# A change to a kernel

A Trainium2 kernel in Tile. Each change is traced through the code before it is run; then its result is given, and at the end why.

## The inputs

From the reference program:

~~~python
D_MODEL = 1024
BATCH = 1
SEQ = 512
DEPTH = 1
N_MIXERS = 4
CHUNK = 64
CONV_K = 5
PLE_DIM = 256
GDN_QK_HEADS = 8
GDN_V_HEADS = 16
GDN_HEAD_DIM = 128
GDN_KEY_WIDTH = GDN_QK_HEADS * GDN_HEAD_DIM
GDN_VAL_WIDTH = GDN_V_HEADS * GDN_HEAD_DIM
GDN_CONV_CH = 2 * GDN_KEY_WIDTH + GDN_VAL_WIDTH
GDN_IN = GDN_CONV_CH + GDN_VAL_WIDTH + 4 * GDN_V_HEADS
M2_D_INNER = 2 * D_MODEL
M2_HEAD_DIM = 64
M2_HEADS = M2_D_INNER // M2_HEAD_DIM
M2_GROUPS = 4
M2_HEADS_PER_GROUP = M2_HEADS // M2_GROUPS
M2_STATE = 128
M2_CONV_CH = M2_D_INNER + 2 * M2_GROUPS * M2_STATE
M2_IN = M2_D_INNER + M2_CONV_CH + 2 * M2_HEADS
HG_EXPAND = 128
HG_HEADS = D_MODEL // HG_EXPAND
HG_WIDTH = HG_HEADS * HG_EXPAND
HG_IN = 5 * HG_WIDTH
GLA_HEADS = 4
GLA_KEY_WIDTH = D_MODEL // 2
GLA_VAL_WIDTH = D_MODEL
GLA_K = GLA_KEY_WIDTH // GLA_HEADS
GLA_V = GLA_VAL_WIDTH // GLA_HEADS
GLA_GATE_RANK = 16
GLA_GATE_TEMP = 16.0
GLA_IN = 2 * GLA_KEY_WIDTH + 2 * GLA_VAL_WIDTH + 2 * GLA_GATE_RANK
~~~

The reference program's inputs, by name, type and shape:

~~~text
x: float32 [1, 512, 1024]
p: float32 [1, 1, 512, 256]
gdn_w_in: float32 [1, 1024, 6208]
gdn_conv_w: float32 [1, 5, 4096]
gdn_a_log: float32 [1, 2, 16]
gdn_dt_bias: float32 [1, 2, 16]
gdn_norm_w: float32 [1, 128]
gdn_w_out: float32 [1, 2048, 1024]
m2_w_in: float32 [0, 1024, 5184]
m2_conv_w: float32 [0, 5, 3072]
m2_conv_b: float32 [0, 3072]
m2_a_log: float32 [0, 2, 32]
m2_dt_bias: float32 [0, 2, 32]
m2_d: float32 [0, 32]
m2_norm_w: float32 [0, 2048]
m2_w_out: float32 [0, 2048, 1024]
hg_w_in: float32 [0, 1024, 5120]
hg_lb_logits: float32 [1, 1024]
hg_norm_w: float32 [0, 128]
hg_w_out: float32 [0, 1024, 1024]
gla_w_in: float32 [0, 1024, 3104]
gla_w_gk: float32 [0, 2, 16, 512]
gla_b_gk: float32 [0, 2, 512]
gla_norm_w: float32 [0, 256]
gla_w_out: float32 [0, 1024, 1024]
ln_g: float32 [1, 2, 1024]
ln_b: float32 [1, 2, 1024]
moe_w_group: float32 [1, 1024, 4]
moe_b_group: float32 [1, 4]
moe_w_router: float32 [1, 1024, 32]
moe_b_router: float32 [1, 32]
moe_w_gate: float32 [1, 4, 8, 1024, 256]
moe_w_up: float32 [1, 4, 8, 1024, 256]
moe_w_down: float32 [1, 4, 8, 256, 1024]
pe_w_gate: float32 [1, 1024, 1024]
pe_w_proj: float32 [1, 256, 1024]
~~~

## The kernel

This version passes the check below. Parts that the changes do not touch are left out, as marked.

~~~python
from contextlib import ExitStack
import concourse.bass as bass
import concourse.tile as tile
from concourse import mybir
from concourse._compat import with_exitstack
F32 = mybir.dt.float32
F32R = mybir.dt.float32r
BF16 = mybir.dt.bfloat16
I32 = mybir.dt.int32
AF = mybir.ActivationFunctionType
OP = mybir.AluOpType
AX = mybir.AxisListType
PSUM = bass.MemoryType.PSUM
P = 128
S = 512
D = 1024
KT = 8
NC_ = 4
NH = 16
NP = 8
ALPHA = 2.0 ** 0.25
# ... lines 22 to 45 stand in the diff
    V, A, G, T = nc.vector, nc.scalar, nc.gpsimd, nc.tensor
    consts = ctx.enter_context(tc.tile_pool(name="consts", bufs=1, side="left"))
    psum = ctx.enter_context(tc.tile_pool(name="psum", bufs=2, space=PSUM))
    def PT(shape, tag):
        return psum.tile(shape, F32, name=tag, bufs=1 if tag in ("pmisc", "ps3") else 2)
    ENG = mybir.EngineType
    tl, tr = ExitStack(), ExitStack()
    cst = consts.tile([P, 6, P], F32, name="cst")
    nc.sync.dma_start(cst, a["cst"])
    ident, UI, US, LI, LS, ones = (cst[:, i, :] for i in range(6))
# ... lines 56 to 66 stand in the diff
    big = tl.enter_context(tc.tile_pool(name="big", bufs=1, side="left"))
    wp = tl.enter_context(tc.tile_pool(name="wp", bufs=4, side="left"))
    hd = tr.enter_context(tc.tile_pool(name="hd", bufs=4, side="right"))
    wk = tr.enter_context(tc.tile_pool(name="wk", bufs=2, side="right"))
    dramp = ctx.enter_context(tc.tile_pool(name="dramp", bufs=1, space=bass.MemoryType.DRAM))
    ab_pool = tl.enter_context(tc.tile_pool(name="ab_pool", bufs=2, side="left"))
    sol = tl.enter_context(tc.tile_pool(name="sol", bufs=1, side="left"))
    xr2 = [ab_pool.tile([P, 4, S], F32, name="E") for _ in range(2)]
    xh = big.tile([P, KT, S], F32R, name="xh")
    xl = big.tile([P, KT, S], F32R, name="xl")
    wab = wp.tile([P, KT, 64], F32, name="wr", bufs=2)
    nc.sync.dma_start(wab, a["w_ab"])
    pab = psum.tile([P, NC_, 64], F32, name="pmisc", bufs=1)
    for kt in range(KT):
        xr = xr2[kt // 4][:, kt % 4]
        nc.sync.dma_start(xr, a["xT"][:, kt, :])
        A.activation(xh[:, kt], xr, AF.Copy)
        V.tensor_tensor(xl[:, kt], xr, xh[:, kt].bitcast(F32), op=OP.subtract)
        for c in range(NC_):
            T.matmul(pab[:, c, :], xr[:, c * P:(c + 1) * P], wab[:, kt, :],
                     start=(kt == 0 and c == 0), stop=(kt == KT - 1), skip_group_check=True)
    sm = tr.enter_context(tc.tile_pool(name="sm", bufs=1, side="right"))
    def sq(n, shape=(P, NC_, 32)):
        return sm.tile(list(shape), F32, name=n)
# ... lines 91 to 93 left out
    A.activation(beta, pab[:, :, 32:64], AF.Exp, scale=-1.0)
    V.tensor_scalar(beta, beta, 1.0, None, op0=OP.add)
    V.reciprocal(beta, beta)
    tmp4 = wk.tile([P, 4, NC_, 32], F32, name="zs")
    e1, u1, d1, m1 = (tmp4[:, i] for i in range(4))
    A.activation(e1, ax, AF.Abs)
    A.activation(e1, e1, AF.Exp, scale=-1.0)
    V.tensor_scalar(u1, e1, 1.0, None, op0=OP.add)
# ... lines 102 to 104 left out
    V.tensor_scalar(m1, d1, 0.0, None, op0=OP.is_equal)
    V.tensor_add(d1, d1, m1)
    V.reciprocal(d1, d1)
# ... lines 108 to 110 left out
    V.tensor_scalar(ax, ax, 0.0, None, op0=OP.max)
# ... lines 112 to 119 left out
    pg = psum.tile([P, 3, NC_, 32], F32, name="pmisc", bufs=1)
    for d in range(2):
        r = g.rearrange("p c (d h) -> p d c h", d=2)[:, d]
        for i, m in enumerate(((UI, LI), (LS, US), (ones, ones))):
# ... lines 124 to 129 left out
    ptg = psum.tile([32, NC_, P], F32, name="pmisc", bufs=1)
    for c in range(NC_):
        T.transpose(ptg[:, c], gc[:, c], ident)
    gcT = wk.tile([32, NC_, P], F32, name="zs")
# ... lines 134 to 148 left out
    for q in range(4):
        s = slice(32 * q, 32 * q + 32)
        V.tensor_copy(negb[s, 0], negm[s, q // 2, s])
    nq2 = sq("nq2", (P, NC_, NP))
    nk2 = sq("nk2", (P, NC_, NP))
    rk2 = sq("rk2", (P, NC_, NP))
    nk = sq("nk", (P, NC_, NP))
# ... lines 156 to 167 stand in the diff
            wr = wp.tile([P, 4, P], F32, name="wr", bufs=2)
            nc.sync.dma_start(wr, src[:, k0:k0 + 4])
            wh = wp.tile([P, 4, P], F32R, name="wh", bufs=BW)
# ... lines 171 to 198 stand in the diff
        for c in range(NC_):
            T.transpose(pt[:, c], kcm[p][:, c * P:(c + 1) * P], ident)
        ktm[p] = hd.tile([P, NC_, P], F32, name="ktm", bufs=BK)
        A.activation(ktm[p], pt, AF.Copy)
        scr = wk.tile([P, P], F32, name="scr")
        for c in range(NC_):
            A.activation(scr, ktm[p][:, c], AF.Square, accum_out=nk2[:, c, p:p + 1])
        pk = psum.tile([P, NC_, P], F32, name="pmisc", bufs=1)
        for c in range(NC_):
            kc = kcm[p][:, c * P:(c + 1) * P]
# ... lines 209 to 216 stand in the diff
        for c in range(NC_):
            T.transpose(pt[:, c], qcm[p][:, c * P:(c + 1) * P], ident)
        scr = wk.tile([P, P], F32, name="scr")
        for c in range(NC_):
            A.activation(scr, pt[:, c], AF.Square, accum_out=nq2[:, c, p:p + 1])
        pk = psum.tile([P, NC_, P], F32, name="pmisc", bufs=1)
        for c in range(NC_):
            T.matmul(pk[:, c], kcm[p][:, c * P:(c + 1) * P], qcm[p][:, c * P:(c + 1) * P],
# ... lines 225 to 246 stand in the diff
                V.tensor_mul(sc[:, :, hs], beta[:, :, hs], rk2[:, :, ps])
                V.tensor_mul(scd[:, :, hs], sc[:, :, hs], egr[:, :, hs])
    def pre(qt):
        Nc = sol.tile([P, 32, 32], F32, name="N")
        for q in range(4):
            u0, t0 = 16 * (q // 2) + 4 * qt, 64 * (q % 2)
            nc.sync.dma_start(Nc[32 * q:32 * q + 32].rearrange("p (h c w) i -> p h c (w i)", h=4, c=4),
                              gcd[u0:u0 + 4, :, t0:t0 + 64][None].to_broadcast([32, 4, NC_, 64]))
        G.tensor_tensor(Nc, Nc, gcj[:, 4 * qt:4 * qt + 4].rearrange("p h c w -> p (h c w)")[:, :, None]
                        .to_broadcast([P, 32, 32]), op=OP.subtract)
        G.tensor_tensor(Nc, Nc, negb.to_broadcast([P, 32, 32]), op=OP.add)
        A.activation(Nc, Nc, AF.Exp)
        return Nc
    def solve(qt, Nc):
        kkc = sol.tile([P, 2, NC_, 2, 32], F32, name="kkc")
        nsc = sol.tile([P, 4, NC_, 2], F32, name="nsc")
        def gather(d, w, s, q):
            for pl in range(2):
                COPY[GE[(2 * d + w + pl) % len(GE)]](kkc[q, pl, :, w], kk[2 * qt + pl][s, :, s])
            V.tensor_scalar(nsc[q, :, :, w], sc[s, :, 16 * d + 4 * qt:16 * d + 4 * qt + 4]
                            .rearrange("p c h -> p h c"), -1.0, None, op0=OP.mult)
        diag(gather)
        for pl in range(2):
            N2 = Nc[:, 16 * pl:16 * pl + 16].rearrange("p (e c w) i -> p e (c w i)", e=2, c=4)
            V.tensor_tensor(N2, N2, kkc[:, pl:pl + 1].rearrange("p o c w i -> p o (c w i)").to_broadcast([P, 2, 256]),
                            op=OP.mult)
        V.tensor_tensor(Nc, Nc, nsc.rearrange("p h c w -> p (h c w)")[:, :, None].to_broadcast([P, 32, 32]),
                        op=OP.mult)
        X = sol.tile([P, 32, 32], F32, name="YT")
        tmp = sol.tile([P, 16 * 16], F32, name="tmp")
        Ni = Nc.rearrange("p u i -> p i u")
        V.transpose(X[:64], Ni[:64])
        V.transpose(X[64:].rearrange("p a b -> p b a"), Ni[64:])
        G.memset(X.rearrange("p a b -> p (a b)")[:, 0:1024:33], 1.0)
# ... lines 281 to 289 stand in the diff
        Tc = sol.tile([P, 32, 32], F32, name="N")
        Xt = X.rearrange("p a b -> p b a")
        Ei, Ti = Ec.rearrange("p u i -> p i u"), Tc.rearrange("p u i -> p i u")
        V.transpose(Ei[:64], X[:64])
        V.transpose(Ei[64:], Xt[64:])
        V.transpose(Ti[:64], Xt[:64])
        V.transpose(Ti[64:], X[64:])
        T32 = sol.tile([P, NC_, 4, 32], F32, name="T32")
        T64 = sol.tile([P, NC_, 4, 64], F32, name="T64")
        def back(d, w, s, q):
            b = s.start // 32
            src = Tc[q].rearrange("p (h c w) i -> p w c h i", h=4, c=4)[:, w]
            if b % 2 == d:
                V.tensor_copy(T32[s], src)
            if b // 2 == d:
                o = 32 * w
                V.tensor_copy(T64[s, :, :, o:o + 32], src)
                if w == d:
# ... lines 308 to 316 stand in the diff
            for cc in range(2):
                c = c0[d] + cc
                dc = wk.tile([P, 4, P], F32, name="dc", bufs=3)
                nc.sync.dma_start(dc, gcd[u0:u0 + 4, c, :][None].to_broadcast([P, 4, P]))
                G.tensor_tensor(dc, dc, negm[:, d:d + 1].to_broadcast([P, 4, P]), op=OP.add)
                for u in range(4):
                    A.activation(dc[:, u], dc[:, u], AF.Exp, bias=ngc[:, c, u0 + u:u0 + u + 1])
                for pl in range(2):
                    p = 2 * qt + pl
                    k = 8 * d + 4 * cc + 2 * pl
                    G.tensor_tensor(AT[:, k:k + 2], dc[:, 2 * pl:2 * pl + 2],
                                    kq[p][:, c:c + 1].to_broadcast([P, 2, P]), op=OP.mult)
                    for e in range(2):
# ... lines 330 to 335 stand in the diff
        diag(back)
# ... lines 337 to 342 stand in the diff
            for u in range(8):
                for b in range(2):
                    f, s = blocks(d, b)
                    T.matmul(pq[s, 8 * d + u], E[f, 8 * d + u, s], T32[f, c0[d] + u // 4, u % 4],
                             start=True, stop=True, skip_group_check=True)
        for d in range(2):
            ds = slice(8 * d, 8 * d + 8)
# ... lines 350 to 355 stand in the diff
            for u in range(8 * d, 8 * d + 8):
                for b in range(2):
                    f, s = blocks(d, b)
                    T.matmul(pe[f, u], Q[s, u], E[s, u, s], start=True, stop=True, skip_group_check=True)
                    if b == d:
                        T.matmul(pt[s, u], E[s, u, s], Q[s, u], start=True, stop=True, skip_group_check=True)
        for d in range(2):
            ds = slice(8 * d, 8 * d + 8)
            for b in range(2):
                f, s = blocks(d, b)
                A.activation(E[f, ds, s], pe[f, ds], AF.Copy)
                if b == d:
# ... lines 368 to 373 stand in the diff
        for d, (f, s) in enumerate(fs):
            for u in range(8):
# ... lines 376 to 391 stand in the diff
        for n in (2 * hf, 2 * hf + 1):
            last = n == NC_ - 1
            for pl in range(2):
                for d in range(2):
                    c = n if d == 0 else NC_ - 1 - n
                    fresh = n < 2
                    p = 2 * qt + pl
# ... lines 399 to 402 left out
                    if n:
                        p1 = psum.tile([P, 2, 2, P], F32, name="ps1")
                        T.matmul(p1[:, 0], kcm[p][:, cs], st[p, d], start=True, stop=True, skip_group_check=True)
                        T.matmul(p1[:, 1], qcm[p][:, cs], st[p, d], start=True, stop=True, skip_group_check=True)
                        r = wk.tile([P, 2, P], F32, name="r", bufs=3)
                        for e in range(2):
                            V.scalar_tensor_tensor(r[:, e], p1[:, 0, e], negc[:, c, h0 + e:h0 + e + 1],
                                                   nv[p][:, c, e], op0=OP.mult, op1=OP.add)
                        for e in range(2):
                            ec = egc[:, c, h0 + e:h0 + e + 1]
                            if fresh:
                                A.activation(oa[:, e], p1[:, 1, e], AF.Copy, scale=ec)
                            else:
                                V.scalar_tensor_tensor(oa[:, e], p1[:, 1, e], ec, oa[:, e], op0=OP.mult, op1=OP.add)
                    else:
                        r = nv[p][:, c]
                    p2 = psum.tile([P, 2, P], F32, name="ps2")
                    for e in range(2):
                        T.matmul(p2[:, e], E[:, us + e], r[:, e], start=True, stop=True, skip_group_check=True)
                    w = wk.tile([P, 2, P], F32, name="w", bufs=3)
                    wd = wk.tile([P, 2, P], F32, name="wd", bufs=3)
                    if not last:
                        V.tensor_tensor(wd, p2, scd[:, c, h0:h0 + 2, None].to_broadcast([P, 2, P]), op=OP.mult)
                    for e in range(2):
                        A.activation(w[:, e], p2[:, e], AF.Copy, scale=sc[:, c, h0 + e:h0 + e + 1])
                    if not last:
                        p4 = psum.tile([P, 2, P], F32, name="ps2")
                        T.matmul(p4, ktm[p][:, c], wd, start=True, stop=True)
                        s2 = wk.tile([P, 2, P], F32, name="st", bufs=6)
# ... lines 432 to 435 left out
                        else:
                            A.activation(s2, p4, AF.Copy)
                        st[p, d] = s2
                    p3 = psum.tile([P, 2, P], F32, name="ps3", bufs=1)
                    for e in range(2):
                        T.matmul(p3[:, e], AT[:, us + e], w[:, e], start=True, stop=True, skip_group_check=True)
                    if n == 0:
# ... lines 443 to 448 stand in the diff
    def finish(p, sink=None):
        oa = oacc[p]
        ms = wk.tile([P, NC_, 2], F32, name="ms")
        scr = wk.tile([P, P], F32, name="scr")
# ... lines 453 to 467 stand in the diff
            pt = psum.tile([P, NC_, P], F32, name="pmisc", bufs=1)
            for c in range(NC_):
                T.transpose(pt[:, c], oa[:, c, e], ident)
            zs = wk.tile([P, S], F32, name="zs")
            nc.sync.dma_start(zs, z_dram[h])
            V.scalar_tensor_tensor(zs, pt.rearrange("p c t -> p (c t)"), nw, zs, op0=OP.mult, op1=OP.mult)
            if sink is None:
                nc.sync.dma_start(oz_dram[h], zs)
            else:
# ... lines 477 to 570 stand in the diff
    p1 = e1.enter_context(tc.tile_pool(name="p1", bufs=1, side="left", reuse_waits="tile"))
    ROW = per.tile([P, 528], F32, name="ROW")
    nc.sync.dma_start(ROW, a["rows"].to_broadcast([P, 528]))
    DESC, Q1, IO256, IO512 = ROW[:, 0:8], ROW[:, 8:16], ROW[:, 16:272], ROW[:, 16:528]
    VAL = per.tile([P, 8, 3], F32, name="VAL")
    nc.sync.dma_start(VAL, a["val"])
    x1 = per.tile([P, NC_, D], F32, name="x1")
    last_in = [nc.sync.dma_start(x1, xacc_d)]
    oh4 = p1.tile([P, 4, S], F32R, name="oh4")
    ol4 = p1.tile([P, 4, S], F32R, name="ol4")
    woh = p1.tile([P, 4, D], F32R, name="woh")
    wol = p1.tile([P, 4, D], F32R, name="wol")
    for h in range(4):
        for n in range(2):
            ns = slice(512 * n, 512 * n + 512)
            wr = p1.tile([P, 512], F32, name="wor", bufs=2)
            last_in.append(nc.sync.dma_start(wr, a["w_out2"][h][:, ns]))
            A.activation(woh[:, h, ns], wr, AF.Copy)
            V.tensor_tensor(wol[:, h, ns], wr, woh[:, h, ns].bitcast(F32), op=OP.subtract)
    for p in (6, 7):
        finish(p, [(oh4[:, 2 * (p - 6) + e], ol4[:, 2 * (p - 6) + e]) for e in range(2)])
# ... lines 592 to 596 left out
    x1d = dramp.tile([S, D], F32, name="x1d")
    def layernorm(dst, src, gb, pool):
        bs = pool.tile([P, 2, 6], F32, name="bs", bufs=2)
        for j in range(2):
            V.bn_stats(bs[:, j], src[:, j * 512:(j + 1) * 512])
# ... lines 602 to 605 left out
        V.tensor_scalar(t.bitcast(I32), x.bitcast(I32), 1, None, op0=OP.arith_shift_right)
        V.tensor_scalar(y.bitcast(I32), t.bitcast(I32), -1.0, float(0x5F3759DF), op0=OP.mult, op1=OP.add)
        V.tensor_scalar(x, x, -0.5, None, op0=OP.mult)
        for _ in range(3):
            V.scalar_tensor_tensor(t, y, x, y, op0=OP.mult, op1=OP.mult)
            V.scalar_tensor_tensor(y, t, 1.5, y, op0=OP.add, op1=OP.mult)
        V.scalar_tensor_tensor(dst, src, mv[:, 0:1], gb[:, 0], op0=OP.subtract, op1=OP.mult)
        V.scalar_tensor_tensor(dst, dst, y, gb[:, 1], op0=OP.mult, op1=OP.add)
# ... lines 614 to 616 left out
    last_in.append(nc.sync.dma_start(lng, a["ln"][:, 0:2].to_broadcast([P, 2, D])))
    wr = rx.tile([P, KT, 36], F32, name="wr")
# ... lines 619 to 622 left out
    for i, c in enumerate((1, 2, 0, 3)):
        ps = [PT([P, 512], "ps1" if i % 2 else "pin") for _ in range(2)]
        for h in range(4):
            for n in range(2):
                for k, (l, r) in enumerate(((oh4, woh), (oh4, wol), (ol4, woh))):
                    T.matmul(ps[n], l[:, h, c * P:(c + 1) * P], r[:, h, 512 * n:512 * n + 512],
                             start=(h == 0 and k == 0), stop=(h == 3 and k == 2))
        for n in range(2):
            V.tensor_tensor(x1[:, c, 512 * n:512 * n + 512], x1[:, c, 512 * n:512 * n + 512], ps[n], op=OP.add)
        layernorm(x1[:, c], x1[:, c], lng, rx)
        xT = rx.tile([P, KT, P], F32, name="xT", bufs=2)
        for n in range(2):
            pt = PT([P, 4, P], "pmisc")
            for k in range(4):
                kt = 4 * n + k
                T.transpose(pt[:, k], x1[:, c, kt * P:(kt + 1) * P], ident)
            A.activation(xT[:, 4 * n:4 * n + 4], pt, AF.Copy)
        for kt in range(KT):
            T.matmul(plg[:, c], xT[:, kt], wr[:, kt], start=(kt == 0), stop=(kt == KT - 1),
                     skip_group_check=True)
        nc.sync.dma_start(x1d[c * P:(c + 1) * P, :], x1[:, c])
        A.activation(x1[:, c], x1[:, c], AF.Copy, scale=ALPHA)
    if dbg is not None and "x1" in dbg:
# ... lines 646 to 648 left out
    def rtile(shape, name, dt=F32, pool=None):
        return (pool or rt).tile([P] + list(shape), dt, name=name)
    lg = rtile((NC_, 36), "lg")
    V.tensor_tensor(lg, plg, br.to_broadcast([P, NC_, 36]), op=OP.add)
# ... lines 653 to 655 left out
    def first_max(src, n, nm):
        mx = rtile((NC_, 1), "mx" + nm)
        V.tensor_reduce(mx[:, :, 0], src, axis=AX.X, op=OP.max)
        oh = rtile((NC_, n), "oh" + nm)
        V.tensor_tensor(oh, src, mx.to_broadcast([P, NC_, n]), op=OP.is_equal)
        V.tensor_tensor(oh, oh, DESC[:, None, 8 - n:8].to_broadcast([P, NC_, n]), op=OP.mult)
        km = rtile((NC_, 1), "km" + nm)
        V.tensor_reduce(km[:, :, 0], oh, axis=AX.X, op=OP.max)
        V.tensor_tensor(oh, oh, km.to_broadcast([P, NC_, n]), op=OP.is_equal)
        return mx, oh
# ... lines 666 to 669 left out
    V.tensor_reduce(el, et, axis=AX.X, op=OP.add)
# ... lines 671 to 674 left out
    for k, o in enumerate((oh1, oh2)):
# ... lines 676 to 692 left out
    ci = rtile((1, 32), "ci", I32)
    V.tensor_scalar(ci, prk[:, NC_:], 1.0, -1.0, op0=OP.max, op1=OP.add)
    V.tensor_scalar(ci, ci, 5, None, op0=OP.arith_shift_right)
    pre = rtile((1, 32), "pre")
    V.memset(pre[:, :, 0:8], 0.0)
    V.tensor_copy(pre[:, :, 8:32], ci[:, :, 0:24])
    for g_ in (2, 3):
        V.tensor_add(pre[:, :, 8 * g_:8 * g_ + 8], pre[:, :, 8 * g_:8 * g_ + 8], pre[:, :, 8 * g_ - 8:8 * g_])
    def of_token(tab, nm, tmp):
        r = rtile((2, NC_), nm)
        V.tensor_tensor(tmp, OH, tab[:, None].to_broadcast([P, 2, NC_, 32]), op=OP.mult)
        V.tensor_reduce(r, tmp, axis=AX.X, op=OP.add)
# ... lines 705 to 708 left out
    tpre = of_token(pre.to_broadcast([P, NC_, 32]), "tpre", t32b)
# ... lines 710 to 712 left out
    for k, o in enumerate((oh1, oh2)):
        V.tensor_tensor(t8, o, IO32[:, None, 0:8].to_broadcast([P, NC_, 8]), op=OP.mult)
        V.tensor_reduce(tq[:, k], t8, axis=AX.X, op=OP.add)
        if k == 0:
            V.tensor_tensor(t8[:, :, 0:4], ohg, IO32[:, None, 0:4].to_broadcast([P, NC_, 4]), op=OP.mult)
            V.tensor_reduce(tg[:, 0], t8[:, :, 0:4], axis=AX.X, op=OP.add)
            V.tensor_copy(tg[:, 1], tg[:, 0])
    ri = rtile((2, NC_), "ri", I32)
    V.tensor_copy(ri, rank)
    bi = rtile((2, 2, NC_), "bi", I32)
    V.tensor_scalar(bi[:, 0], ri, 5, None, op0=OP.arith_shift_right)
# ... lines 724 to 728 left out
    V.scalar_tensor_tensor(sel, b_, 3.0, tpre, op0=OP.add, op1=OP.add)
    dsel = rtile((2, NC_), "dsel")
    V.tensor_sub(dsel, tg, sel)
    V.scalar_tensor_tensor(dsel, b_, 0.0, dsel, op0=OP.is_equal, op1=OP.mult)
    V.tensor_add(sel, sel, dsel)
    main = rtile((2, NC_), "main")
    V.tensor_scalar(main, sel, 8.0, None, op0=OP.is_lt)
    sl = rtile((2, NC_), "sl")
    V.scalar_tensor_tensor(sl, sel, 32.0, u_, op0=OP.mult, op1=OP.add)
    gid = rtile((2, NC_), "gid")
    V.scalar_tensor_tensor(gid, tq, 256.0, sl, op0=OP.mult, op1=OP.add)
    V.scalar_tensor_tensor(gid, gid, 1.0, main, op0=OP.add, op1=OP.mult)
    sq_ = per.tile([P, 8, 8], F32, name="sq_")
    V.tensor_tensor(sq_, gid.rearrange("p k c -> p (k c)")[:, None, :].to_broadcast([P, 8, 8]),
                    Q1[:, :, None].to_broadcast([P, 8, 8]), op=OP.subtract)
    jf = rtile((8, 4, 3), "jf")
    V.tensor_tensor(jf, IO32[:, None, 0:4, None].to_broadcast([P, 8, 4, 3]),
                    pre[:, 0].rearrange("p (g q) -> p q g", g=4)[:, :, None, 1:4].to_broadcast([P, 8, 4, 3]),
                    op=OP.is_ge)
    jr = rtile((8, 4), "jr")
    V.tensor_reduce(jr, jf, axis=AX.X, op=OP.add)
    jsel = per.tile([P, 8, 4], I32, name="jsel")
# ... lines 751 to 753 left out
    V.tensor_tensor(ge, gl, gm.to_broadcast([P, NC_, 4]), op=OP.subtract)
# ... lines 755 to 759 left out
    V.tensor_reduce(gp[:, :, 0], ge, axis=AX.X, op=OP.add)
    den = rtile((NC_, 1), "den")
    V.scalar_tensor_tensor(den, e2, 1.0, gp, op0=OP.add, op1=OP.mult)
    V.reciprocal(cw[:, 0], den[:, :, 0])
# ... lines 764 to 772 left out
    def table(hot, cols, nm):
# ... lines 774 to 783 left out
        gi = per.tile([P, 16], I32, name="gi" + nm)
# ... lines 785 to 787 left out
        V.scalar_tensor_tensor(gf, yf, 1.0e5, gf, op0=OP.mult, op1=OP.add)
# ... lines 789 to 796 left out
        V.tensor_scalar(sec, sel, 4.0, None, op0=OP.is_ge)
# ... lines 798 to 800 left out
        V.scalar_tensor_tensor(col, tq, 2.0, sec, op0=OP.mult, op1=OP.add)
        V.scalar_tensor_tensor(col, col, 1.0, main, op0=OP.add, op1=OP.mult)
# ... lines 803 to 811 left out
    def table_over():
        lim = rtile((1, 32), "lim")
        V.tensor_scalar(lim, pre, -32.0, 160.0, op0=OP.mult, op1=OP.add)
        V.tensor_scalar(lim, lim, 32.0, None, op0=OP.max)
        nb = rtile((1, 32), "nb")
        V.tensor_sub(nb, cnt, lim)
        nbi = rtile((1, 32), "nbi", I32)
        V.tensor_scalar(nbi, nb, 0.0, 127.0, op0=OP.max, op1=OP.add)
        V.tensor_scalar(nbi, nbi, 7, None, op0=OP.arith_shift_right)
# ... lines 821 to 831 left out
        ntot = per.tile([P, 1], I32, name="ntot")
# ... lines 833 to 840 left out
        V.tensor_reduce(ef, le, axis=AX.X, op=OP.add)
        ei = rtile((NL,), "ei", I32)
        V.tensor_copy(ei, ef)
        elist = per.tile([P, 2, NL], I32, name="elist")
        V.tensor_scalar(elist[:, 0], ei, 7, None, op0=OP.bitwise_and)
        V.tensor_scalar(elist[:, 1], ei, 3, None, op0=OP.arith_shift_right)
# ... lines 847 to 849 left out
        oi = rtile((2, 2, NC_), "oi", I32)
        V.tensor_copy(oi[:, 0], tlim)
        V.tensor_scalar(oi[:, 1], oi[:, 0], 127, None, op0=OP.bitwise_and)
        V.tensor_scalar(oi[:, 0], oi[:, 0], 7, None, op0=OP.arith_shift_right)
# ... lines 854 to 865 left out
    with tc.tile_pool(name="pjp", bufs=1, side="left", reuse_waits="tile") as pjp:
        pT = pjp.tile([P, 2, S], F32, name="pT")
# ... lines 868 to 870 left out
        for c in range(NC_):
            pj = pjp.tile([P, D], F32, name="pj", bufs=2)
            for n in range(2):
                ps = PT([P, 512], "pin")
                for f in range(2):
                    T.matmul(ps, pT[:, f, c * P:(c + 1) * P], wpj[:, f, 512 * n:512 * n + 512],
                             start=(f == 0), stop=(f == 1))
                A.activation(pj[:, 512 * n:512 * n + 512], ps, AF.Copy)
# ... lines 879 to 881 left out
    ek = t2.enter_context(tc.tile_pool(name="ek", bufs=2, side="left", reuse_waits="tile"))
# ... lines 883 to 889 left out
    def flip_x(xg):
        xgT = ek.tile([P, KT, 256], F32, name="xgT")
        def part(k2):
            pt = PT([P, 2, 256], "ps3" if k2 % 2 else "pmisc")
            for i in range(2):
                for t in range(2):
                    T.transpose(pt[:, i, t * P:(t + 1) * P], xg[:, t, (2 * k2 + i) * P:(2 * k2 + i + 1) * P], ident)
            A.activation(xgT[:, 2 * k2:2 * k2 + 2], pt, AF.Copy)
        return xgT, [lambda k2=k2: part(k2) for k2 in range(4)]
    def stage(w, js):
        ws = ek.tile([P, 4, 512], F32, name="ws", bufs=WS)
        for p in range(4):
            src = w[:, bass.ds(js[p], 1)]
            if ROLE[p] == ENG.DVE:
                V.tensor_copy(ws[:, p:p + 1], src)
            else:
                A.activation(ws[:, p:p + 1], src, AF.Copy)
        return ws
    def quad(ps, l, w, first, last):
        for j in range(4):
            T.matmul(ps[32 * j:32 * j + 32], l[:, 32 * j:32 * j + 32], w[:, j], start=first, stop=last,
# ... lines 911 to 914 left out
    def act(pg):
        h = ek.tile([P, 256], F32, name="h")
        A.activation(h, pg[:, 0:256], AF.Silu)
        V.tensor_mul(h, h, pg[:, 256:512])
        return h
    def flip_h(h):
        pt = PT([P, 2, P], "pmisc")
        for f in range(2):
            T.transpose(pt[:, f], h[:, f * P:(f + 1) * P], ident)
        hT = ek.tile([P, 2, P], F32, name="hT", bufs=4)
        A.activation(hT, pt, AF.Copy)
        return hT
    def load_gu(q, kt):
        w = ring.tile([P, 4, 512], F32, name="w")
        i = nc.sync.dma_start(w, a["w_gu"][q, kt])
        if q == 0 and kt == 0:
            for j in last_in:
                after(i, j)
# ... lines 933 to 937 left out
    def up(q, xgT, js, fill):
        pg = [PT([P, 512], "ps1" if q % 2 else "pin") for _ in range(2)]
        ws = stage(gu[0], js)
        for kt in range(KT):
            w, s_ = gu[kt], ws
            if kt < KT - 1:
                ws = stage(gu[kt + 1], js)
            quad(pg[0], xgT[:, kt, 0:P], w, kt == 0, kt == KT - 1)
            quad(pg[1], xgT[:, kt, P:2 * P], s_, kt == 0, kt == KT - 1)
            if q < 7:
                gu[kt] = load_gu(q + 1, kt)
            if fill:
                fill.pop(0)()
        return pg
    def slots(q):
        oh = e2.tile([P, 2, 512], F32R, name="oh", bufs=1)
        for t in range(2):
            V.tensor_scalar(oh[:, t], IO512, gfm[:, 2 * q + t:2 * q + t + 1], None, op0=OP.is_equal)
        return oh
    def down(q, hT, js, fill):
        ys = []
        ws = stage(dn[0, 0], js)
        for n in range(2):
            py = [PT([P, 512], "ps2") for _ in range(2)]
            for f in range(2):
                w, s_ = dn[n, f], ws
                if n + f < 2:
                    ws = stage(dn[NF[2 * n + f + 1]], js)
# ... lines 966 to 971 left out
            for t in range(2):
                A.activation(y[:, t, 0], py[t], AF.Copy)
                V.tensor_tensor(y[:, t, 1], py[t], y[:, t, 0].bitcast(F32), op=OP.subtract)
            ys.append(y)
            if fill:
                fill.pop(0)()
        return ys
    def combine(oh, y, c, tag):
        pc = PT([P, 512], tag)
        for t in range(2):
            for i in range(2):
                T.matmul(pc, oh[:, t, c * P:(c + 1) * P], y[:, t, i], start=(t + i == 0), stop=(t + i == 2))
# ... lines 984 to 987 left out
    def overflow():
        nv_ = nc.values_load(ntot[0:1, 0:1], min_val=0, max_val=NL)
        with tc.For_i(0, nv_, 1) as i:
            q = nc.values_load(elist[0:1, 0, bass.ds(i, 1)], min_val=0, max_val=7)
            j = nc.values_load(elist[0:1, 1, bass.ds(i, 1)], min_val=0, max_val=3)
            ii = per.tile([P, 1], I32, name="ii")
# ... lines 994 to 1001 left out
            xt = ek.tile([P, 4, 512], F32, name="ws", bufs=WS)
            for n in range(2):
                pt = PT([P, 4, P], "pmisc")
                for k in range(4):
                    T.transpose(pt[:, k], xg[:, (4 * n + k) * P:(4 * n + k + 1) * P], ident)
                A.activation(xt[:, n].rearrange("p (k t) -> p k t", k=4), pt, AF.Copy)
            pg = PT([P, 512], "ps2")
            for k4 in range(2):
                w = ek.tile([P, 4, 512], F32, name="ws", bufs=WS)
                for k in range(4):
                    kt = 4 * k4 + k
                    nc.sync.dma_start(w[:, k:k + 1], a["w_gu"][bass.ds(q, 1), kt, :, bass.ds(j, 1)]
                                      .rearrange("o p j f -> (o p) j f"))
                    T.matmul(pg, xt[:, k4, k * P:(k + 1) * P], w[:, k], start=(kt == 0), stop=(kt == KT - 1))
            hT = flip_h(act(pg))
            w = ek.tile([P, 4, 512], F32, name="ws", bufs=WS)
# ... lines 1018 to 1025 left out
            oh = e2.tile([P, 2, 512], F32, name="oh", bufs=1)
            for k in range(2):
                V.tensor_scalar(oh[:, k], IO512, ff[:, k:k + 1], None, op0=OP.is_equal)
            for c in range(NC_):
                for n in range(2):
                    ns = slice(512 * n, 512 * n + 512)
                    for k in range(2):
                        pc = PT([P, 512], "ps2")
                        T.matmul(pc, oh[:, k, c * P:(c + 1) * P], y[:, ns], start=True, stop=True)
                        V.scalar_tensor_tensor(z[:, c, ns], pc, cw[:, k, c:c + 1], z[:, c, ns], op0=OP.mult,
                                               op1=OP.add)
    NF = [(n, f) for n in range(2) for f in range(2)]
    gu = [load_gu(0, kt) for kt in range(KT)]
# ... lines 1039 to 1044 left out
    e2 = t2.enter_context(tc.tile_pool(name="e2", bufs=1, side="left", reuse_waits="tile"))
    xgT, parts = flip_x(xg.pop(0))
    for f in parts:
        f()
    overflow()
    xg.append(fetch(1))
    jss = [quad_js(0)]
    fill = []
    for q in range(8):
# ... lines 1054 to 1057 left out
        pg = up(q, xgT, js, fill)
        h = [act(p) for p in pg]
        parts = []
        if q < 6:
            xg.append(fetch(q + 2))
        if q < 7:
            xgT, parts = flip_x(xg.pop(0))
# ... lines 1065 to 1069 left out
        oh = slots(q)
# ... lines 1071 to 1073 left out
        fill = [lambda q=q, c=c, n=n, y=y, oh=oh: add(q, c, n, combine(oh, y, c, "ps1" if q % 2 else "pin"))
# ... lines 1075 to 1091 left out
    def flip(c):
        r = []
        for n in range(2):
            pt = PT([P, 4, P], "ps3" if n else "pmisc")
# ... lines 1096 to 1120 left out
    sgs = ek.tile([P, 4, 512], F32, name="ws", bufs=WS)
# ... lines 1122 to 1143 left out
    for c in range(NC_):
        pg = [PT([P, 512], "ps2" if c % 2 else "ps1") for _ in range(2)]
        order = [(n, kt) for n in range(2) for kt in range(KT)] if c else [(n, kt) for kt in range(KT) for n in range(2)]
# ... lines 1147 to 1217 left out
~~~

## The check

Each version is built for the chip and then run in the instruction-level simulator with its race detector on. The run must end, and the outputs must be finite and agree with the reference within bounds. A version can fail by a data race, a semaphore race, a deadlock, NaN or inf, wrong values, a read of memory that it has not written, or a refusal by the build. The simulator fills memory that was never written with NaN and refuses most reads of bytes that still belong to an earlier tile. Tile gives a tile its slot at its first write; tiles of one tag take their slots in the order in which the code first writes them, while other ready work may be reordered; a deadlock over slots is found when the kernel is built. The race detector takes semaphore waits and drains, with what follows from them, as order. Queue order serves between TensorE's matmuls and transposes, except in the row-tile case below; on another engine it does not order a compute instruction's write after an earlier compute instruction's read, whatever the distance. It also counts as data races, when nothing orders them, two engines on one PSUM bank and 32-partition quadrant, reads included; two matmuls from different row tiles of one tiling mode into one bank and quadrant; and two Pool instructions in which different Q7 cores both read or both write the same 16 partitions, the cores being counted from each operand's start partition. A wait on an engine's compute instruction covers its earlier compute instructions. Most reads of SBUF or PSUM bytes last written under another tensor's name are refused, padding included.

## Change 1, to the kernel above

~~~diff
--- before.py
+++ after.py
@@ -22,24 +22,25 @@
 EPS = 1e-6
 LN_EPS = 1e-5
 NEG = -1.0e30
-NZ = (6, 5, 5, 0)
+PK = ("v4 v5 v6 v7 z0 z1", "k4 q4 k5 q5 n2 z2 z3", "v8 v9 v10 v11 z4 z5", "k6 q6 k7 q7 n3 z6 z7", "v12 v13 v14 v15 z8 z9",
+      "z10 z11 z12 z13 z14 z15", "", "")
 OVQ = 3
 RA = 13
 WB = 2
 WS = 3
 KQ = 4
 YB = 1
+HSTEP = 0
+HBUILD = 0
 HSOLVE = 0
-HBUILD = 0
-HSTEP = 500
-ORD = 2
+F6 = 0
 GE = "V"
-BKK = 2
+BKK = 4
+BKQ = 3
 BK = 6
-BW = 3
-BKQ = 2
-BSOL = 1
-SG = 0
+BW = 2
+BNV = 4
+BTH = 1
 @with_exitstack
 def program(ctx: ExitStack, tc: tile.TileContext, a: dict, out: bass.AP, dbg=None):
     nc = tc.nc
@@ -56,11 +57,13 @@
     c1 = tl.enter_context(tc.tile_pool(name="c1", bufs=1, side="left"))
     cvw = c1.tile([P, 32, 5], F32, name="cvw")
     nc.sync.dma_start(cvw, a["conv_w"])
+    V.tensor_scalar(cvw, cvw, 0.5, None, op0=OP.mult)
     gdnv = c1.tile([P, 2, 32], F32, name="gdnv")
     nc.sync.dma_start(gdnv[:, 0], a["a_log"].to_broadcast([P, 32]))
     nc.sync.dma_start(gdnv[:, 1], a["dt_bias"].to_broadcast([P, 32]))
     nw = c1.tile([P, 1], F32, name="nw")
     nc.sync.dma_start(nw, a["norm_w"])
+    V.tensor_scalar(nw, nw, 0.5, None, op0=OP.mult)
     negm = c1.tile([P, 2, P], F32, name="negm")
     V.tensor_scalar(negm[:, 0], LS, NEG, None, op0=OP.mult)
     V.tensor_scalar(negm[:, 1], US, NEG, None, op0=OP.mult)
@@ -156,12 +159,11 @@
     sc = sq("sc")
     scd = sq("scd")
     COPY = dict(G=G.tensor_copy, V=V.tensor_copy, A=lambda o, i: A.activation(o, i, AF.Copy))
-    mark = {}
     def after(ins, gate):
         if gate is not None:
             tc.add_manual_dep(ins.ins, gate.ins.name, mybir.DependencyInfo(
                 mybir.DependencyClass.NoSync, mybir.DependencyReason.DATA), reason="order")
-    def project(src, parts, gate=None):
+    def project(src, parts):
         ps = psum.tile([P, S], F32, name="pin")
         nk_ = len(parts)
         for k0 in range(0, nk_, 4):
@@ -171,28 +173,34 @@
             A.activation(wh, wr, AF.Copy)
             wl = wp.tile([P, 4, P], F32R, name="wl", bufs=BW)
             G.tensor_tensor(wl, wr, wh.bitcast(F32), op=OP.subtract)
-            for k in range(4):
-                h, lo = parts[k0 + k]
-                for n, (l, r) in enumerate(((wh, h), (wh, lo), (wl, h))):
-                    i = T.matmul(ps, l[:, k], r, start=(k0 + k == 0 and n == 0),
-                                 stop=(k0 + k == nk_ - 1 and n == 2))
-                    if k0 + k == 0 and n == 0:
-                        after(i, gate)
-        mark["pin"] = i
+            for w, n in ((wh, 0), (wh, 1), (wl, 0)):
+                for k in range(4):
+                    T.matmul(ps, w[:, k], parts[k0 + k][n], start=(k0 + k + n == 0 and w is wh),
+                             stop=(k0 + k == nk_ - 1 and w is wl))
         return ps
     xparts = [(xh[:, kt], xl[:, kt]) for kt in range(KT)]
-    def inproj(m, gate=None):
-        return project(a["w_in"][m], xparts, gate)
+    def inproj(m):
+        return project(a["w_in"][m], xparts)
     def conv_silu(ps, m, dst):
         y = wk.tile([P, S], F32, name="cv")
         A.activation(y, ps, AF.Copy, scale=cvw[:, m, 2:3])
         for j, (lo, hi) in ((0, (2, 512)), (1, (1, 512)), (3, (0, 511)), (4, (0, 510))):
             V.scalar_tensor_tensor(y[:, lo:hi], ps[:, lo + j - 2:hi + j - 2], cvw[:, m, j:j + 1],
                                    y[:, lo:hi], op0=OP.mult, op1=OP.add)
-        A.activation(dst, y, AF.Silu)
+        th = wk.tile([P, S], F32, name="th", bufs=BTH)
+        A.activation(th, y, AF.Tanh)
+        V.scalar_tensor_tensor(y if dst is None else dst, th, 1.0, y, op0=OP.add, op1=OP.mult)
+        return y
     kcm, qcm, ktm, nv, kk, kq = {}, {}, {}, {}, {}, {}
-    def do_k(p, gate=None):
-        ps = inproj(8 + p, gate)
+    def rsqrt(y, x, t):
+        V.tensor_scalar(t.bitcast(I32), x.bitcast(I32), 1, None, op0=OP.arith_shift_right)
+        V.tensor_scalar(y.bitcast(I32), t.bitcast(I32), -1.0, float(0x5F3759DF), op0=OP.mult, op1=OP.add)
+        for _ in range(3):
+            V.tensor_tensor(t, y, y, op=OP.mult)
+            V.scalar_tensor_tensor(t, t, -0.5, x, op0=OP.mult, op1=OP.mult)
+            V.scalar_tensor_tensor(y, t, 1.5, y, op0=OP.add, op1=OP.mult)
+    def do_k(p):
+        ps = inproj(8 + p)
         kcm[p] = hd.tile([P, S], F32, name="kcm", bufs=BK)
         conv_silu(ps, 8 + p, kcm[p])
         pt = psum.tile([P, NC_, P], F32, name="pmisc", bufs=1)
@@ -209,8 +217,8 @@
             T.matmul(pk[:, c], kc, kc, start=(c == 0), stop=True, skip_group_check=True)
         kk[p] = hd.tile([P, NC_, P], F32, name="kk", bufs=BKK)
         A.activation(kk[p], pk, AF.Copy)
-    def do_q(p, gate=None):
-        ps = inproj(p, gate)
+    def do_q(p):
+        ps = inproj(p)
         qcm[p] = hd.tile([P, S], F32, name="qcm", bufs=BK)
         conv_silu(ps, p, qcm[p])
         pt = psum.tile([P, NC_, P], F32, name="pmisc", bufs=1)
@@ -225,22 +233,24 @@
                      start=(c == 0), stop=True, skip_group_check=True)
         kq[p] = hd.tile([P, NC_, P], F32, name="kq", bufs=BKQ)
         A.activation(kq[p], pk, AF.Copy)
-    def do_v(h, gate=None):
-        ps = inproj(16 + h, gate)
-        vc = wk.tile([P, S], F32, name="vc", bufs=1)
-        conv_silu(ps, 16 + h, vc)
+    def do_v(h):
+        ps = inproj(16 + h)
+        vc = conv_silu(ps, 16 + h, None)
         pt = psum.tile([P, NC_, P], F32, name="pmisc", bufs=1)
         for c in range(NC_):
             T.transpose(pt[:, c], vc[:, c * P:(c + 1) * P], ident)
         if h % 2 == 0:
-            nv[h // 2] = hd.tile([P, NC_, 2, P], F32, name="nv", bufs=3)
+            nv[h // 2] = hd.tile([P, NC_, 2, P], F32, name="nv", bufs=BNV)
         V.tensor_tensor(nv[h // 2][:, :, h % 2], pt,
                         nk[:, :, h // 2:h // 2 + 1].to_broadcast([P, NC_, P]), op=OP.mult)
     def norms(qt):
         ps = slice(2 * qt, 2 * qt + 2)
         V.tensor_scalar(nk2[:, :, ps], nk2[:, :, ps], EPS, None, op0=OP.add)
         V.reciprocal(rk2[:, :, ps], nk2[:, :, ps])
-        A.activation(nk[:, :, ps], nk2[:, :, ps], AF.Sqrt)
+        t = wk.tile([P, NC_, 2], F32, name="ms")
+        rsqrt(nk[:, :, ps], nk2[:, :, ps], t)
+        V.tensor_mul(nk[:, :, ps], nk[:, :, ps], nk2[:, :, ps])
+        V.tensor_scalar(nq2[:, :, ps], nq2[:, :, ps], EPS, EPS * P, op0=OP.add, op1=OP.mult)
         for d in range(2):
             for e in range(2):
                 hs = slice(16 * d + 4 * qt + e, 16 * d + 4 * qt + 4, 2)
@@ -281,9 +291,9 @@
         for m in range(1, 31):
             n = 31 - m
             t = tmp[:, :n * m].rearrange("p (a b) -> p a b", a=n)
-            (G if m <= SG else V).tensor_tensor(t, X[:, m + 1:, m:m + 1].to_broadcast([P, n, m]),
+            V.tensor_tensor(t, X[:, m + 1:, m:m + 1].to_broadcast([P, n, m]),
                             X[:, m:m + 1, :m].to_broadcast([P, n, m]), op=OP.mult)
-            (G if m <= SG else V).tensor_tensor(X[:, m + 1:, :m], X[:, m + 1:, :m], t, op=OP.add)
+            V.tensor_tensor(X[:, m + 1:, :m], X[:, m + 1:, :m], t, op=OP.add)
         return X
     def lay(qt, X):
         Ec = sol.tile([P, 32, 32], F32, name="Ec")
@@ -308,9 +318,11 @@
                     G.memset(T64[s, :, :, 32 - o:64 - o], 0.0)
         diag(back)
         return Ec, T32, T64
+    eat = {}
     def build(qt, hf, Ec, T32, T64):
         E = ab_pool.tile([P, 16, P], F32, name="E")
         AT = ab_pool.tile([P, 16, P], F32, name="AT")
+        eat[qt, hf] = E, AT
         c0 = (2 * hf, 2 - 2 * hf)
         for d in range(2):
             u0 = 16 * d + 4 * qt
@@ -330,6 +342,7 @@
                         hh = 16 * d + 2 * p + e
                         V.scalar_tensor_tensor(E[:, k + e], dc[:, 2 * pl + e],
                                                sc[:, c, hh:hh + 1], kk[p][:, c], op0=OP.mult, op1=OP.mult)
+                yield
         def back(d, w, s, q):
             src = Ec[q].rearrange("p (h c w) i -> p w c h i", h=4, c=4)[:, w, c0[d]:c0[d] + 2]
             A.activation(E[s, 8 * d:8 * d + 8, s].rearrange("p (c h) i -> p c h i", c=2), src, AF.Copy)
@@ -337,6 +350,7 @@
         def blocks(d, b):
             f, s = (2 * b, 2 * b + 1) if d == 0 else (2 * b + 1, 2 * b)
             return slice(32 * f, 32 * f + 32), slice(32 * s, 32 * s + 32)
+        yield
         pq = psum.tile([P, 16, 32], F32, name="ps1")
         Q = wk.tile([P, 16, 32], F32, name="Q")
         for d in range(2):
@@ -350,6 +364,7 @@
             for b in range(2):
                 f, s = blocks(d, b)
                 A.activation(Q[s, ds], pq[s, ds], AF.Copy, scale=-1.0)
+        yield
         pe = psum.tile([P, 16, 32], F32, name="ps2")
         pt = psum.tile([P, 16, 32], F32, name="ps1")
         for d in range(2):
@@ -368,6 +383,7 @@
                     o = f.start % 64
                     V.tensor_copy(T64[s, c0[d]:c0[d] + 2, :, o:o + 32],
                                   pt[s, ds].rearrange("p (c h) i -> p c h i", c=2))
+        yield
         fs = ((slice(0, 64), slice(64, 128)), (slice(64, 128), slice(0, 64)))
         pq = psum.tile([P, 8, 64], F32, name="ps1")
         Q = wk.tile([P, 8, 64], F32, name="Q")
@@ -376,16 +392,17 @@
                 T.matmul(pq[s, u], E[f, 8 * d + u, s], T64[f, c0[d] + u // 4, u % 4], start=True, stop=True,
                          skip_group_check=True)
         A.activation(Q, pq, AF.Copy, scale=-1.0)
+        yield
         pe = psum.tile([P, 8, 64], F32, name="ps2")
         for d, (f, s) in enumerate(fs):
             for u in range(8):
                 T.matmul(pe[f, u], Q[s, u], E[s, 8 * d + u, s], start=True, stop=True, skip_group_check=True)
         for d, (f, s) in enumerate(fs):
             A.activation(E[f, 8 * d:8 * d + 8, s], pe[f], AF.Copy)
-        return E, AT
     oacc = {}
     st = {}
-    def steps(qt, hf, E, AT):
+    def steps(qt, hf):
+        E, AT = eat[qt, hf]
         if hf == 0:
             for pl in range(2):
                 oacc[2 * qt + pl] = hd.tile([P, NC_, 2, P], F32, name="oacc", bufs=2)
@@ -443,6 +460,7 @@
                         A.activation(oa, p3, AF.Copy)
                     else:
                         V.tensor_add(oa, p3, oa)
+                    yield
     ozd = dramp
     z_dram = [ozd.tile([P, S], F32, name=f"zd{h}") for h in range(NH)]
     oz_dram = [ozd.tile([P, S], F32, name=f"ozd{h}") for h in range(NH)]
@@ -453,15 +471,10 @@
         for c in range(NC_):
             for e in range(2):
                 A.activation(scr, oa[:, c, e], AF.Square, accum_out=ms[:, c, e:e + 1])
-        rq2 = wk.tile([P, NC_, 1], F32, name="rq2")
-        V.tensor_scalar(rq2[:, :, 0], nq2[:, :, p], EPS, 1.0 * P, op0=OP.add, op1=OP.mult)
-        V.reciprocal(rq2, rq2)
+        V.scalar_tensor_tensor(ms, ms, 1.0 / P, nq2[:, :, p:p + 1].to_broadcast([P, NC_, 2]), op0=OP.mult, op1=OP.add)
         f = wk.tile([P, NC_, 2], F32, name="ff")
-        V.scalar_tensor_tensor(f, ms, 1.0 / P, rq2.to_broadcast([P, NC_, 2]), op0=OP.mult, op1=OP.mult)
-        V.tensor_scalar(f, f, EPS, None, op0=OP.add)
-        V.reciprocal(f, f)
-        V.tensor_tensor(f, f, rq2.to_broadcast([P, NC_, 2]), op=OP.mult)
-        A.activation(f, f, AF.Sqrt)
+        t = wk.tile([P, NC_, 2], F32, name="rq2")
+        rsqrt(f, ms, t)
         G.tensor_tensor(oa, oa, f[:, :, :, None].to_broadcast([P, NC_, 2, P]), op=OP.mult)
         for e in range(2):
             h = 2 * p + e
@@ -477,94 +490,93 @@
                 oh, ol = sink[e]
                 A.activation(oh, zs, AF.Copy)
                 V.tensor_tensor(ol, zs, oh.bitcast(F32), op=OP.subtract)
-    def do_z(h, gate=None):
-        ps = inproj(32 + h, gate)
-        zs = wk.tile([P, S], F32, name="zs")
-        A.activation(zs, ps, AF.Silu)
-        nc.sync.dma_start(z_dram[h], zs)
-    def products(qt, gate=None):
-        for p in (2 * qt, 2 * qt + 1):
-            do_k(p, gate)
-            do_q(p, gate)
-        norms(qt)
+    def do_z(h):
+        ps = inproj(32 + h)
+        th = wk.tile([P, S], F32, name="th", bufs=BTH)
+        A.activation(th, ps, AF.Tanh, scale=0.5)
+        V.scalar_tensor_tensor(th, th, 1.0, ps, op0=OP.add, op1=OP.mult)
+        nc.sync.dma_start(z_dram[h], th)
     def hp(f, off, *args):
         if not off:
             return f(*args)
         with tc.high_priority(off):
             return f(*args)
     xacc_d = dramp.tile([P, NC_, D], F32, name="xacc")
-    zt = list(range(NH))
-    def do_z4(qt):
-        nonlocal zt
-        for h in zt[:NZ[qt]]:
-            do_z(h)
-        zt = zt[NZ[qt]:]
-    def prod(qt):
-        N = pre(qt)
-        products(qt)
-        X[qt] = solve(qt, N)
+    def fill():
+        oh8 = big.tile([P, KT, S], F32R, name="xh")
+        ol8 = big.tile([P, KT, S], F32R, name="xl")
+        ov = [(oh8[:, h], ol8[:, h]) for h in range(8)]
+        for n in ("kcm", "qcm", "ktm"):
+            ov.append(tuple(hd.tile([P, S], F32R, name=n, bufs=BK) for _ in range(2)))
+        o2 = hd.tile([P, 2, S], F32R, name="nv", bufs=BNV)
+        ov.append((o2[:, 0], o2[:, 1]))
+        for h, (oh, ol) in enumerate(ov):
+            o = wk.tile([P, S], F32, name="zs")
+            nc.sync.dma_start(o, oz_dram[h])
+            A.activation(oh, o, AF.Copy)
+            V.tensor_tensor(ol, o, oh.bitcast(F32), op=OP.subtract)
+        yield
+        for m in range(8):
+            ps = project(a["w_out"][m], ov)
+            yc = wk.tile([P, S], F32, name="cv")
+            A.activation(yc, ps, AF.Copy)
+            pt = psum.tile([P, NC_, P], F32, name="pin")
+            for c in range(NC_):
+                T.transpose(pt[:, c], yc[:, c * P:(c + 1) * P], ident)
+            xm = wk.tile([P, NC_, P], F32, name="zs")
+            nc.sync.dma_start(xm, a["x"][:, :, m * P:(m + 1) * P])
+            V.scalar_tensor_tensor(xm, xm, ALPHA, pt, op0=OP.mult, op1=OP.add)
+            nc.sync.dma_start(xacc_d[:, :, m * P:(m + 1) * P], xm)
+            yield
+    def weave(*streams):
+        order = sorted(((lo + (hi - lo) * (i + 0.5) / n, k) for k, (n, _, _, lo, hi) in enumerate(streams)
+                        for i in range(n)))
+        for _, k in order:
+            n, g, off, *_ = streams[k]
+            if off:
+                with tc.high_priority(off):
+                    next(g, None)
+            else:
+                next(g, None)
+        for n, g, *_ in streams:
+            for _ in g:
+                pass
+    def projections(names):
+        for w in names.split():
+            {"k": do_k, "q": do_q, "v": do_v, "z": do_z, "n": norms}[w[0]](int(w[1:]))
+            yield
+    def parts(f, items):
+        for i in items:
+            f(i)
+            yield
+    N = pre(0)
     X = {}
-    if ORD == 0:
-        prod(0)
-        sv = lay(0, X[0])
-        for h in range(4):
-            do_v(h)
-        eA = build(0, 0, *sv)
-    else:
-        prod(0)
-        sv = lay(0, X[0])
-        eA = build(0, 0, *sv)
-        for h in range(4):
-            do_v(h)
-        if ORD >= 2:
-            prod(1)
-    for qt in range(4):
-        eB = hp(build, HBUILD, qt, 1, *sv)
-        if ORD <= 1 and qt < 3:
-            prod(qt + 1)
-        if qt < 3:
+    for _ in projections("k0 q0 k1 q1 n0"):
+        pass
+    X[0] = solve(0, N)
+    sv = lay(0, X[0])
+    weave((9, build(0, 0, *sv), 0, 0, 1), (9, projections("v0 k2 q2 v1 k3 q3 n1 v2 v3"), 0, 0, 1))
+    N = pre(1)
+    X[1] = solve(1, N)
+    for k in range(8):
+        qt, hf = k // 2, k % 2
+        if hf == 1 and qt < 3:
             sv = lay(qt + 1, X[qt + 1])
-        if ORD == 3 and qt < 2:
-            prod(qt + 2)
-        hp(steps, HSTEP, qt, 0, *eA)
-        hp(steps, HSTEP, qt, 1, *eB)
-        if qt < 3:
-            if ORD == 4:
-                eA = hp(build, HBUILD, qt + 1, 0, *sv)
-            for h in range(4 * qt + 4, 4 * qt + 8):
-                do_v(h)
-            if ORD != 4:
-                eA = hp(build, HBUILD, qt + 1, 0, *sv)
-        if ORD in (2, 4) and qt < 2:
-            prod(qt + 2)
-        do_z4(qt)
-        if qt < 3:
-            for p in (2 * qt, 2 * qt + 1):
-                finish(p)
-        if qt == 3:
-            oh8 = big.tile([P, KT, S], F32R, name="xh")
-            ol8 = big.tile([P, KT, S], F32R, name="xl")
-            ov = [(oh8[:, h], ol8[:, h]) for h in range(8)]
-            for n in ("kcm", "qcm", "ktm"):
-                ov.append(tuple(hd.tile([P, S], F32R, name=n, bufs=BK) for _ in range(2)))
-            o2 = hd.tile([P, 2, S], F32R, name="nv", bufs=3)
-            ov.append((o2[:, 0], o2[:, 1]))
-            for h, (oh, ol) in enumerate(ov):
-                o = wk.tile([P, S], F32, name="zs")
-                nc.sync.dma_start(o, oz_dram[h])
-                A.activation(oh, o, AF.Copy)
-                V.tensor_tensor(ol, o, oh.bitcast(F32), op=OP.subtract)
-            for m in range(8):
-                ps = project(a["w_out"][m], ov)
-                yc = wk.tile([P, S], F32, name="cv")
-                A.activation(yc, ps, AF.Copy)
-                pt = psum.tile([P, NC_, P], F32, name="pin")
-                for c in range(NC_):
-                    T.transpose(pt[:, c], yc[:, c * P:(c + 1) * P], ident)
-                xm = wk.tile([P, NC_, P], F32, name="zs")
-                nc.sync.dma_start(xm, a["x"][:, :, m * P:(m + 1) * P])
-                V.scalar_tensor_tensor(xm, xm, ALPHA, pt, op0=OP.mult, op1=OP.add)
-                nc.sync.dma_start(xacc_d[:, :, m * P:(m + 1) * P], xm)
+        if hf == 0 and qt in (1, 2):
+            X[qt + 1] = solve(qt + 1, pre(qt + 1))
+        ws = [(8, steps(qt, hf), HSTEP, 0, 1)]
+        if k < 7:
+            ws.append((9, build((k + 1) // 2, (k + 1) % 2, *sv), HBUILD, 0, 1))
+        if hf == 0 and qt:
+            ws.append((2, parts(finish, (2 * qt - 2, 2 * qt - 1)), 0, 0, 0.5))
+        if k == 6:
+            fl = fill()
+            ws.append((1 + F6, (next(fl) for _ in range(1 + F6)), 0, 0.5, 1))
+        if k == 7:
+            ws.append((8 - F6, fl, 0, 0, 1))
+        if PK[k]:
+            ws.append((len(PK[k].split()), projections(PK[k]), 0, 0, 1))
+        weave(*ws)
     tl.close()
     per = ctx.enter_context(tc.tile_pool(name="per", bufs=1, side="left", reuse_waits="tile"))
     e1 = ExitStack()
~~~

### Trace

1. Hunks in order.
   - Constants: `PK` replaces `NZ`/`ORD`; `BKK` 2→4, `BKQ` 2→3, `BW` 3→2, `BNV` 4, `BTH` 1.
   - `cvw` and `nw` are halved in place.
   - `project`: loop order; `gate` and `mark` go.
   - `conv_silu` and `do_z`: Tanh in place of Silu, tag `th`; `do_v` drops `vc` for `cv`.
   - `rsqrt` added; `norms` and `finish` use it; `nq2` is rescaled in place; `rq2` becomes [P,4,2].
   - `solve`: the G choice goes.
   - `build` and `steps` become generators joined through `eat`.
   - Main sequence: `fill`, `weave`, `projections`, `parts`, and a loop of 8.

2. Is the Tanh algebra right? `cvw` halved gives y = c/2, and `(th + 1.0) * y` = (1+tanh(c/2))·c/2 = silu(c). In `do_z` no half is applied, so th = 2·silu(z); `nw` halved restores it in `finish`. The in-place output `y` has equal access patterns. `do_z` has one PSUM input, `ps`, legal by the Trainium skill's PSUM page. The ACT read and VectorE read of `ps` are ordered through `th`. Correct.

3. `rsqrt`: seed, then t = y², t = (−0.5t)·x, y = (t+1.5)·y: Newton for x^−½. x = nk2+EPS > 0, and multiplying by nk2 gives its root. In `finish` the old f was sqrt(rq2/(ms/P·rq2+EPS)) with rq2 = 1/((nq2+EPS)P), which equals 1/sqrt(ms/P + EPS·P·(nq2+EPS)). The new `nq2` holds exactly (nq2+EPS)·EPS·P, written for each pair by `norms` before that pair's `finish`. The seed's fp32 rounding at about 5e8 is a few tens of units, which the three Newton iterations absorb. Values agree.

4. `project` flags: does a second `start` clear the bank midway? `k0 + k + n == 0 and w is wh` holds only for k0=0, k=0, n=0. `stop` holds only on wl at the last k. With nk_=8 or 12 every (k, term) is issued once. One group owns the bank. Closed.

5. Yield counts: `build` has 4 yields in the (d,cc) loops, one after `back`, one after Q, one after `pe/pt`, one after the second Q, then its tail: 9, matching the weave's 9. `steps` gives 2·2·2 = 8. `fill` gives 1+8; k=6 takes 1, k=7 takes 8. Any leftover is drained by `for _ in g`.

6. Emission order of data.
   - First trip, k=0: `eat[0,0]` exists from the first weave; v0–v3 are done; build(0,1) uses sv of qt 0.
   - k=1: lay(1), with X[1] already solved; build(1,0).
   - k=2: solve(2) needs kk4, kk5 and n2, all in `PK[1]`.
   - k=4: solve(3) needs `PK[3]`. k=5: lay(3).
   - nv4,5 come at k=2 and nv6,7 at k=4, each when its steps start. Could v8 land after the steps that read nv4? Those are steps(2,0) at k=4, so no.
   - finish(0),(1) at k=2 need z0–z3 (k=0,1); finish(2),(3) at k=4 need z4–z7 (k=2,3); finish(4),(5) at k=6 need z8–z11 (k=4,5). All 16 z are present.
   - `fill` loads oz 0–11 at position 0.75 of k=6, after finish(5) at 0.375. Closed.

7. Slots of `oacc`, 2 buffers. At k=2 the first steps item sits at 0.0625 and writes oacc[2], while finish(0), the last reader of oacc[0], is emitted at 0.125. Is there a cycle? The write waits for the old tile's release, which waits for all its accessors. Only a dependence of finish(0) on that write would deadlock. finish(0) uses `ms`, `scr`, `ff`, `rq2`, `zs` and `pmisc`. Its `pmisc` follows v8's (0.083), whose nv4 slot is nv0's, free after steps(0,1). The `ps3` and `w` tiles stalled behind the oacc write belong to steps alone. Here `pmisc` needs the older chain too; step 8 follows it.

8. Slots of `kq`, 3 buffers: kq3 needs kq0, kq4 needs kq1, kq5 needs kq2.
   - q3 is emitted in the first weave, but kq0 is last read in build(0,1) at k=0. q3's `pk` holds the one `pmisc` meanwhile, so v2 and v3 stall. build(0,1)'s four kq stages use `dc`, E, AT, sc and kk, with no PSUM. norms(1) needs only q3's Square, issued from the earlier `pt`. No cycle.
   - q5 at k=1 waits for kq2, read last in build(1,1) at k=2. So v8 and finish(0) wait on build(1,1)'s kq stages. These need E and AT slots from (0,1), released by steps(0,1), and `dc`; nothing of steps(1,0). No cycle with step 7.
   - q7 at k=3 waits for kq4, read in build(2,1) at k=4: the same shape, with E/AT of (1,1) free after steps(1,1). kq6 takes kq3's slot after build(1,1).
   Tags are allocated in first-write order while other ready work passes, so these resolve.

9. Other tags.
   - `kk` 4: kk4,5 reuse kk0,1 after build(0,1); kk6,7 follow build(1,1).
   - `nv` 4: nv4,5 follow steps(0,1), nv6,7 follow steps(1,1), and `o2` at k=6 follows steps(2,1).
   - `kcm/qcm/ktm` 6: k6,k7 follow qt 0; `fill` takes two per tag freed by qt 1.
   - `xh/xl`: last projections in `PK[5]`, before `fill`.
   - E/AT 2: (k+1) needs (k−1), whose steps are all emitted.
   - `th` 1 and `cv` 2: v2 and v3 may hold both `cv` while `pmisc` is stalled; later v and z wait behind them, but build(0,1) uses neither. Closed.
   - `ps1`/`ps2` are now interleaved between build and steps. A steps tile queued behind a build tile needs that build's E stages, which need only already emitted steps of k−1. No cycle.

10. PSUM races: in `build`, `pq[s]` takes row group f for one s only: (0→1),(2→3),(1→0),(3→2). `pe` and `pt` likewise have one row group per quadrant per tile. On slot reuse the next tile waits for the readers, which waited for the matmuls. The interleaving puts other matmuls in other banks. No conflict.

11. Space, visible bytes.
    - Left: consts 3072, c1 1952, big 32768, wp 12288, ab 32768, sol 21632 = 104480.
    - Right: hd 75776; wk about 37056.
    - Sum 217312, plus `sm` with several 512-byte tiles, some in left-out lines, about 6 KiB: near 223500.
    - The earlier version by the same sum is 211168 plus `sm`, about 217300, already above 208 KiB (212992), so the 16 KiB scratch cannot be fully deducted here. Against 224 KiB (229376) about 5.7 KiB remains. The total is not exact because of the left-out lines; no overflow is shown.

12. Names: `parts`, `fill` and `pre` are rebound only after the loop. `mark`, `zt` and `gate` have no printed later use. Generators hold their own qt and hf. `nw` is still read by finish(6),(7) after `tl.close()`; the tiles at its bytes are `ROW`'s, which finish does not read, so no cycle.

13. Weighing: nothing definite is found. The riskiest access is the write of the new `oacc` ahead of `finish` in code order, closed by finish's independence from `steps` and by build's kq stages using no PSUM. Residual risks are scheduler slot handling and space. The forecast is a pass.

Verdict before the run: it passes the check (chance of passing: 77 in 100).

### Result

The version passed the check.

## Why change 1 passed

A near version produced NaN or inf:

~~~text
NonfiniteError: ozd10_264 has 65536 nan elements, 100%
~~~

From that version to this one:

~~~diff
--- before.py
+++ after.py
@@ -530,7 +530,8 @@
             yield
     def weave(*streams):
-        order = sorted((((i + 0.5) / n, k) for k, (n, *_) in enumerate(streams) for i in range(n)))
+        order = sorted(((lo + (hi - lo) * (i + 0.5) / n, k) for k, (n, _, _, lo, hi) in enumerate(streams)
+                        for i in range(n)))
         for _, k in order:
-            n, g, off = streams[k]
+            n, g, off, *_ = streams[k]
             if off:
                 with tc.high_priority(off):
@@ -538,5 +539,5 @@
             else:
                 next(g, None)
-        for n, g, off in streams:
+        for n, g, *_ in streams:
             for _ in g:
                 pass
@@ -555,5 +556,5 @@
     X[0] = solve(0, N)
     sv = lay(0, X[0])
-    weave((9, build(0, 0, *sv), 0), (8, projections("v0 k2 q2 v1 k3 q3 n1 v2 v3"), 0))
+    weave((9, build(0, 0, *sv), 0, 0, 1), (9, projections("v0 k2 q2 v1 k3 q3 n1 v2 v3"), 0, 0, 1))
     N = pre(1)
     X[1] = solve(1, N)
@@ -564,16 +565,16 @@
         if hf == 0 and qt in (1, 2):
             X[qt + 1] = solve(qt + 1, pre(qt + 1))
-        ws = [(8, steps(qt, hf), HSTEP)]
+        ws = [(8, steps(qt, hf), HSTEP, 0, 1)]
         if k < 7:
-            ws.append((9, build((k + 1) // 2, (k + 1) % 2, *sv), HBUILD))
+            ws.append((9, build((k + 1) // 2, (k + 1) % 2, *sv), HBUILD, 0, 1))
         if hf == 0 and qt:
-            ws.append((2, parts(finish, (2 * qt - 2, 2 * qt - 1)), 0))
+            ws.append((2, parts(finish, (2 * qt - 2, 2 * qt - 1)), 0, 0, 0.5))
         if k == 6:
             fl = fill()
-            ws.append((1 + F6, (next(fl) for _ in range(1 + F6)), 0))
+            ws.append((1 + F6, (next(fl) for _ in range(1 + F6)), 0, 0.5, 1))
         if k == 7:
-            ws.append((8 - F6, fl, 0))
+            ws.append((8 - F6, fl, 0, 0, 1))
         if PK[k]:
-            ws.append((len(PK[k].split()), projections(PK[k]), 0))
+            ws.append((len(PK[k].split()), projections(PK[k]), 0, 0, 1))
         weave(*ws)
     tl.close()
~~~

The weak place is `fill`, which loads `oz_dram[h]` for `h` 0 to 11 in k=6, while `finish(4)` and `finish(5)`, woven into the same k, still have to store heads 8 to 11. A weave only fixes the order in which the code emits instructions, and a load emitted before its store has no earlier write to wait for.

The near version spread every stream over the whole interval with `(i + 0.5) / n`. In k=6 the two finishes sat at 0.25 and 0.75 and the single `fill` item at 0.5. The load of head 10 was therefore emitted before `finish(5)` had stored it. The message fits: `ozd10_264` with 65536 NaN is 128 × 512, the whole tile, never written. Head 11 has the same order, though no message names it.

This version gives each stream a range: `(2, parts(finish, ...), 0, 0, 0.5)` puts the finishes at 0.125 and 0.375, and `0, 0.5, 1` puts `fill` at 0.75. All twelve stores precede the loads.

The kernel before the change ran `finish(p)` for `qt < 3` in straight-line code, before the loads under `if qt == 3`. The deciding rule, NaN in unwritten memory, is the simulator's; the emission order is read from the code.

On a chip. No chip run of this version is shown, and a pass in the simulator leaves that open.

The trace in hindsight. Step 6 decided it: "at position 0.75 of k=6, after finish(5) at 0.375" recounts correctly. Step 13 nevertheless ranks the `oacc` write as riskiest.

Two side statements are false. Step 6 says of nv4,5 and nv6,7 "each when its steps start": they are made at k=2 and k=4, their steps start at k=4 and k=6, as its next sentences show for nv4. Step 8 says `norms(1)` "needs only q3's Square": it also reads `nk2`, and `nq2` for both pairs, so the Squares of k2, q2 and k3 count too.

Step 11 rests on left-out lines, and step 12's placing of `ROW` on the bytes of `nw` is a guess. The pass settles the slot-cycle and space doubts for this build.

To carry over. When straight-line code is turned into interleaved generators, compute the emission position of every DRAM store and of the load that reads it back, since a load emitted first gets no dependency on the store.
